# A change to a kernel

A Trainium2 kernel in Tile for eight cores. Each change is traced through the code before it is run; then its result is given, and at the end why.

## The inputs

From the reference program:

~~~python
D_MODEL = 1024
BATCH = 1
SEQ = 512
DEPTH = 1
DEC_BATCH = 1
DEC_SEQ = 1024
PAST_LEN = 128
HEAD_DIM = 64
HQ_A = 8
HKV_A = 2
H_B = 8
D_MIX = (HQ_A + H_B) * HEAD_DIM
SPLITS = (HQ_A * HEAD_DIM,
          HQ_A * HEAD_DIM + HKV_A * HEAD_DIM,
          HQ_A * HEAD_DIM + 2 * HKV_A * HEAD_DIM,
          HQ_A * HEAD_DIM + 2 * HKV_A * HEAD_DIM + H_B * HEAD_DIM,
          HQ_A * HEAD_DIM + 2 * HKV_A * HEAD_DIM + 2 * H_B * HEAD_DIM)
D_IN = HQ_A * HEAD_DIM + 2 * HKV_A * HEAD_DIM + 3 * H_B * HEAD_DIM
WINDOW = 128
BLK = 128
ROPE_THETA = 500000.0
ROT_DIM = HEAD_DIM // 4
GRID_W = 64
NA_ROWS = 8
NA_COLS = 16
NA_QROWS = 2
N_COLBLK = GRID_W // NA_COLS
KEY_COLS = 2 * NA_COLS
N_EXPERTS = 16
CAP_FACTOR = 2
D_EXPERT = 2 * D_MODEL
RMS_EPS = 1e-6
NEG_INF = -1e30
kernel_name = "hymba_window_natten_ec_moe_encoder"
_drawn_inputs = setup_float32
def setup_float32(seed: int = 0) -> dict:
    key = jax.random.key(0)
    ks = jax.random.split(key, 16)
    f32 = jnp.float32
    nrm = lambda k, shape, s: jax.random.normal(k, shape, f32) * s
    return {
        "x_prompt": nrm(ks[0], (BATCH, SEQ, D_MODEL), 1.0),
        "x_sample": nrm(ks[1], (DEC_BATCH, DEC_SEQ, D_MODEL), 1.0),
        "g_attn": 1.0 + nrm(ks[2], (DEPTH, D_MODEL), 0.01),
        "w_in": nrm(ks[3], (DEPTH, D_MODEL, D_IN), D_MODEL ** -0.5),
        "g_out_a": 1.0 + nrm(ks[4], (DEPTH, HQ_A * HEAD_DIM), 0.01),
        "g_out_b": 1.0 + nrm(ks[5], (DEPTH, H_B * HEAD_DIM), 0.01),
        "sink_a": nrm(ks[6], (DEPTH, HQ_A), 0.5),
        "rpb_b": nrm(ks[7], (DEPTH, H_B, 2 * NA_ROWS - 1, 2 * NA_COLS - 1), 0.1),
        "w_out": nrm(ks[8], (DEPTH, D_MIX, D_MODEL), D_MIX ** -0.5),
        "g_ffn": 1.0 + nrm(ks[9], (DEPTH, D_MODEL), 0.01),
        "w_router": nrm(ks[10], (DEPTH, D_MODEL, N_EXPERTS), D_MODEL ** -0.5),
        "w_gate": nrm(ks[11], (DEPTH, N_EXPERTS, D_MODEL, D_EXPERT), D_MODEL ** -0.5),
        "w_up": nrm(ks[12], (DEPTH, N_EXPERTS, D_MODEL, D_EXPERT), D_MODEL ** -0.5),
        "w_down": nrm(ks[13], (DEPTH, N_EXPERTS, D_EXPERT, D_MODEL), D_EXPERT ** -0.5),
        "g_final": 1.0 + nrm(ks[14], (D_MODEL,), 0.01),
    }
def setup_float32(seed=0):
    import zlib
    import numpy as np
    out = dict(_drawn_inputs(seed))
    spreads = {}
    factors = {'g_attn': 3.62,
     'g_out_a': 7.271,
     'g_out_b': 17.638,
     'sink_a': 64.0,
     'g_ffn': 6.211,
     'g_final': 32.886}
    for name, (base, spread) in spreads.items():
        noise = np.random.default_rng([zlib.crc32(name.encode()), seed]).standard_normal(out[name].shape)
        drawn = base * np.exp(spread * noise) if base else spread * noise
        out[name] = __import__('jax').numpy.asarray(drawn.astype(out[name].dtype))
    for name, factor in factors.items():
        out[name] = (out[name] * factor).astype(out[name].dtype)
    return out
def setup_inputs():
    return {k: jnp.asarray(v).astype(jnp.bfloat16) for k, v in setup_float32(0).items()}
~~~

## The kernel

This version passes the check below. Parts that the changes do not touch are left out, as marked.

~~~python
import numpy as np
import concourse.bass as bass
from concourse import mybir
BF = mybir.dt.bfloat16
FH = mybir.dt.float16
F32 = mybir.dt.float32
I32 = mybir.dt.int32
AF = mybir.ActivationFunctionType
ALU = mybir.AluOpType
AX = mybir.AxisListType
NEG = -1e30
EPS = 1e-6
CH = ("core_a", "core_b", "hbm")
GROUPS = [list(range(8))]
# ... lines 15 to 24 left out
def _consts():
# ... lines 26 to 41 left out
        for cc in range(64):
            J[g * 64 + 63 - cc, g * 64 + cc] = 1.0
    c["flip"] = J
    cm = np.zeros((128, 64))
# ... lines 46 to 49 left out
        cm[q] = NEG
        cm[q, cs:cs + 16] = 0.0
        rm[q, 8 if g == 0 else 0] = NEG
    c["colm"] = cm
    c["rowm"] = rm
    names, offs, parts, o = list(c), {}, [], 0
    for n in names:
        offs[n] = (o, c[n].shape[1])
        parts.append(c[n])
        o += c[n].shape[1]
    big = np.concatenate(parts, axis=1).astype(np.float32)
# ... lines 61 to 64 left out
    ib = np.concatenate([np.repeat(rs, 2, axis=1), rp], axis=1).astype(np.int32)
    tokid = np.broadcast_to(np.arange(1024)[None, :], (128, 1024)).astype(np.float32)
# ... lines 67 to 69 left out
    cs_, sn_ = np.cos(ang), np.sin(ang)
    cst = np.concatenate([np.concatenate([cs_, cs_], 0), np.concatenate([sn_, sn_], 0)], axis=1).astype(np.float32)
    return big, offs, fbig, ib, tokid, cst
def kernel(tc, ins, outs):
    nc = tc.nc
    big, offs, fbig, ibig, tokid_np, cst = _consts()
    d_big = nc.inline_tensor(big, name="cbig")
    d_f = nc.inline_tensor(fbig, name="cf")
    d_i = nc.inline_tensor(ibig, name="ci")
    d_t = nc.inline_tensor(tokid_np, name="ctok")
    d_cs = nc.inline_tensor(cst, name="ccs")
    pad = nc.dram_tensor("rpbpad", [1, 1024], BF)
    hd = {"p": nc.dram_tensor("hdp", [512, 1024], FH), "s": nc.dram_tensor("hds", [1024, 1024], FH)}
    SY, DA = mybir.DependencyClass.Sync, mybir.DependencyReason.DATA
    import contextlib
    es = contextlib.ExitStack()
    with es:
        cp = es.enter_context(tc.sbuf_pool(name="const", bufs=1))
# ... lines 88 to 93 stand in the diff
            return ps.tile([128, 512 if dt == F32 else 1024], dt, name=tag, tag=tag, bufs=2 if tag == "tb" else 1)
        def coll(out, in_, pattern, kind, stream=None):
            with tc.collective(replica_groups=GROUPS, shared_outs=[out], sems=1, stream=stream) as cc:
# ... lines 97 to 104 stand in the diff
        nc.scalar.preload_act_table_set("natural_log_exp_and_others")
        def pace(inst, mark):
# ... lines 107 to 114 stand in the diff
        iota, iota64 = CF[:, 128:129], CF[:, 129:130]
        ident_t = cp.tile([128, 128], BF, name="ident")
        identh = cp.tile([128, 128], FH, name="identh")
        nc.vector.tensor_copy(identh[:], identf)
        nc.vector.tensor_copy(ident_t[:], identf)
        ident = ident_t[:]
        ones = cp.tile([128, 128], BF, name="ones")
        nc.gpsimd.memset(ones[:], 1.0)
        gload = cp.tile([16, 128], BF, name="gload")
        nc.scalar.dma_start(out=gload[0:8, :], in_=ins["g_attn"][0].rearrange("(k p) -> k p", p=128))
        nc.scalar.dma_start(out=gload[8:16, 0:64], in_=ins["g_out_a"][0].rearrange("(k p) -> k p", p=64))
        nc.scalar.dma_start(out=gload[8:16, 64:128], in_=ins["g_out_b"][0].rearrange("(k p) -> k p", p=64))
        eps = cp.tile([128, 1], F32, name="eps")
        nc.vector.memset(eps[:], EPS)
# ... lines 129 to 153 stand in the diff
        nc.vector.tensor_copy(gT[:], gps[:, 0:16])
        def rstd_of(ssq, n, scale):
            ln = sp.tile([128, 1], F32, name="ln")
            r = sp.tile([128, 1], F32, name="rstd")
            ACT(out=ln[:n], in_=ssq, func=AF.Ln, bias=eps[:n], scale=scale)
            ACT(out=r[:n], in_=ln[:n], func=AF.Exp, scale=-0.5)
# ... lines 160 to 184 stand in the diff
            nc.sync.dma_start(out=T[g * 64:(g + 1) * 64], in_=src)
        sink = cp.tile([128, 1], BF, name="sink")
        nc.sync.dma_start(out=sink[:], in_=ins["sink_a"][0:1, 0:1].broadcast_to([128, 1]))
        CI = cp.tile([128, 24], I32, name="CI")
        gffn = cp.tile([128, 1024], BF, name="gffn")
# ... lines 190 to 196 stand in the diff
            if ch == 0:
                return xall["p"][:, k, :, :]
            return xall["s"][:, 4 * (ch - 1):4 * ch, k, :]
        qmarks = []
        def qkv(ch):
            o = ch * 512
            pq = pst("tb")
            for k in range(8):
                mm(pq[:], wi[:, k, 0:128], xrhs(ch, k), start=(k == 0), stop=(k == 7))
            ACT(out=qA[0:64, o:o + 512], in_=pq[0:64], func=AF.Copy, scale=0.125)
            TS(out=qB[64:128, o:o + 512], in0=pq[64:128], scalar1=0.125, scalar2=None, op0=ALU.mult)
            yield
            pk = pst("tb")
            for k in range(8):
# ... lines 211 to 218 stand in the diff
                mm(rp[:], cc_["rot"], dst[:, o:o + 512], start=True, stop=True)
                TT(out=t1[:, a], in0=rp[0:16], in1=CS[:, 1, o:o + 512], op=ALU.mult)
            yield
            TT(out=QK[0:16, :, o:o + 512], in0=t1[:], in1=t2[:], op=ALU.add)
            for half in range(2):
                pv = pst("tb")
                for i2 in range(2):
                    i = half * 2 + i2
                    for k in range(8):
                        if ch == 0:
                            l = xall["p"][:, k, 2 * i:2 * i + 2, :].rearrange("p a t -> p (a t)")
                        else:
                            l = xall["s"][:, 4 * (ch - 1) + i, k, :]
                        mm(pv[:, i2 * 128:(i2 + 1) * 128], l, wi[:, k, 256:384], start=(k == 0), stop=(k == 7))
                nc.vector.tensor_copy(vS[:, 4 * ch + 2 * half:4 * ch + 2 * half + 2, :], pv[:, 0:256].rearrange("p (a t) -> p a t", a=2))
                yield
        def drain(g):
            for _ in g:
                pass
# ... lines 238 to 246 stand in the diff
                         (gfin[:], ins["g_final"].rearrange("(a d) -> a d", a=1).broadcast_to([128, 1024])),
# ... lines 248 to 255 stand in the diff
                if mark is not None:
                    pace(i, mark)
        def load_gu(e, which, q, mark=None):
            t = wtile()
            w = ins["w_gate" if which == 0 else "w_up"][0, e, :, q * 512:(q + 1) * 512].rearrange("(k p) f -> p k f", p=128)
            wsplit(t, lambda h_: w[:, 4 * h_:4 * h_ + 4, :], 4, mark)
            return t
        def load_d(e, q, pool=None, mark=None):
            t = wtile(pool)
            w = ins["w_down"][0, e, q * 512:(q + 1) * 512, :].rearrange("(k p) d -> p k d", p=128)
            wsplit(t, lambda h_: w[:, 2 * h_:2 * h_ + 2, :], 2, mark)
            return t
        W = {}
# ... lines 269 to 280 stand in the diff
            nm, n, nb, tb, vb = ("p", idx, 4, 0, 0) if idx < 4 else ("s", idx - 4, 8, 512, 4)
            rows = nb * 2
            q0 = tb + n * 128
            lo, hi = max(0, n - 1), min(nb - 1, n + 1)
            NA = (hi - lo + 1) * 128
            r0 = 2 * n
            if rows > 8 and 4 <= r0 <= rows - 6:
                ks, nk, bias = r0 - 4, 9, Ti[:, :, :]
            else:
                ks = 0 if r0 < 4 or rows == 8 else rows - 8
                st = ks - r0 + 7
                nk, bias = 8, T[:, st:st + 8, :]
            k0 = tb + ks * 64
            d = nk - 8
            s_ = psc()
            if d:
                mm(s_[:, 448:512], qB[:, q0:q0 + 128], kT[:, k0:k0 + 64], start=True, stop=False)
                mm(s_[:, 448:512], cc_["flip"], bias[:, 0, :], start=False, stop=True)
            mm(s_[:, 0:NA], qA[:, q0:q0 + 128], kT[:, tb + lo * 128: tb + lo * 128 + NA], start=True, stop=False)
            if n > 0:
                mm(s_[:, 0:128], ident, cc_["mprev"], start=False, stop=False)
            if n < nb - 1:
                mm(s_[:, NA - 128:NA], ident, cc_["mnext"], start=False, stop=False)
            mm(s_[:, NA:NA + 1], ident, sink[:], start=False, stop=True)
            mm(s_[:, 512:1024], qB[:, q0:q0 + 128], kT[:, k0 + d * 64:k0 + d * 64 + 512], start=True, stop=False)
            mm(s_[:, 512:1024], cc_["flip"], bias[:, d:d + 8, :], start=False, stop=True)
            NB = nk * 64
            g = idx // 4
            if idx % 4 == 0:
                grp[g] = dict(den=sp.tile([128, 2, 4], F32, name="den"))
            den = grp[g]["den"]
            mA = sp.tile([128, 1], F32, name="mA", bufs=3)
            mB = sp.tile([128, 1], F32, name="mB", bufs=3)
            nc.vector.tensor_reduce(out=mA[:], in_=s_[:, 0:NA + 1], axis=AX.X, op=ALU.max, negate=True)
            nc.vector.tensor_reduce(out=mB[:], in_=s_[:, 1024 - NB:1024], axis=AX.X, op=ALU.max, negate=True)
            PA = sp.tile([128, 385], FH, name="PA", bufs=3)
            ACT(out=PA[:, 0:NA + 1], in_=s_[:, 0:NA + 1], func=AF.Exp, bias=mA[:], accum_out=den[:, 0, idx % 4:idx % 4 + 1])
            PB = PBs[idx % NPB]
            attn_marks.append(ACT(out=PB[:, 0:NB], in_=s_[:, 1024 - NB:1024], func=AF.Exp, bias=mB[:], accum_out=den[:, 1, idx % 4:idx % 4 + 1]))
            return dict(g=g, idx=idx, PA=PA, PB=PB, tA=NA // 128, tB=4 + d, lo=lo, ks=ks, vb=vb)
        def tail(b):
            tA, tB = b["tA"], b["tB"]
            pt_ = pst("ta", FH)
            for i in range(tA):
                nc.tensor.transpose(pt_[:, i * 128:(i + 1) * 128], b["PA"][:, i * 128:(i + 1) * 128], identh[:])
            PT = sp.tile([128, 1024], FH, name="PT", bufs=3)
            w = (tA + tB) * 128
            for i in range(tB):
                j = tA + i
                nc.tensor.transpose(pt_[:, j * 128:(j + 1) * 128], b["PB"][:, i * 128:(i + 1) * 128], identh[:])
            if b["idx"] % 2:
                nc.vector.tensor_copy(PT[:, 0:w], pt_[:, 0:w])
            else:
                ACT(out=PT[:, 0:w], in_=pt_[:, 0:w], func=AF.Copy)
            b["PT"] = PT
        def pv(b):
            tA, tB, PT, g = b["tA"], b["tB"], b["PT"], grp[b["g"]]
            i4 = b["idx"] % 4
            if i4 == 0:
                g["po"] = pst("po")
            po = g["po"]
            c0 = i4 * 128
            for i in range(tA):
                mm(po[:, c0:c0 + 64], PT[:, i * 128:(i + 1) * 128], vS[:, b["vb"] + b["lo"] + i, 0:64], start=(i == 0), stop=(i == tA - 1))
            for i in range(tB):
                j = tA + i
                mm(po[:, c0 + 64:c0 + 128], PT[:, j * 128:(j + 1) * 128], vS[:, b["vb"] + b["ks"] // 2 + i, 64:128], start=(i == 0), stop=(i == tB - 1))
            if i4 == 3:
                rd = sp.tile([128, 2, 4], F32, name="rd")
                nc.vector.reciprocal(rd[:], g["den"][:])
                ob = sp.tile([128, 4, 2, 64], FH, name="ob", bufs=1)
                TT(out=ob[:], in0=po[:].rearrange("p (n a d) -> p n a d", n=4, a=2),
                   in1=rd[:].rearrange("p a n -> p n a").unsqueeze(3).broadcast_to([128, 4, 2, 64]), op=ALU.mult)
                g["ob"] = ob
        def gfinish(gi):
            ob = grp[gi]["ob"]
            ot = pst("ta", FH)
            for i in range(4):
                nc.tensor.transpose(ot[:, i * 128:(i + 1) * 128], ob[:, i].rearrange("p a d -> p (a d)"), identh[:])
            dst = oT["p"][:].rearrange("p a t -> p (a t)") if gi == 0 else oT["s"][:, (gi - 1) * 4:gi * 4, :].rearrange("p a t -> p (a t)")
            ACT(out=dst, in_=ot[:, 0:512], func=AF.Copy)
        x2, hh, res = {}, {}, {}
        def post(nm):
# ... lines 364 to 374 stand in the diff
                mm(pn[:, 0:n], bones[:], sq[:, k, :], start=(k == 0), stop=(k == 7))
            lnt = sp.tile([128, 128], F32, name="lnt", bufs=1)
            rsb = sp.tile([128, 128], FH, name="rsb", bufs=1)
            ACT(out=lnt[:, 0:n], in_=pn[:, 0:n], func=AF.Ln, bias=eps[:], scale=1.0 / 512)
            ACT(out=rsb[:, 0:n], in_=lnt[:, 0:n], func=AF.Exp, scale=-0.5)
# ... lines 380 to 393 stand in the diff
            ssq = sp.tile([128, 1], F32, name="ssq")
            TT(out=ssq[:n], in0=ss2[:n, 0:1], in1=ss2[:n, 1:2], op=ALU.add)
            r = rstd_of(ssq[:n], n, 1.0 / 1024)
            h = cp.tile([n, 1024], FH, name="h" + nm)
            for c in range(2):
                cs_ = slice(c * 512, (c + 1) * 512)
                STT(out=h[:, cs_], in0=x2_[:, cs_], scalar=r[:n], in1=gffn[:n, cs_], op0=ALU.mult, op1=ALU.mult)
            x2[nm], hh[nm] = x2_, h
            yield
            hp = cp
            hT = sp.tile([128, 8, 128], FH, name="hT", bufs=1)
            for c in range(2):
                tp = pst("tb", FH)
# ... lines 407 to 409 left out
                if nm == "p":
# ... lines 411 to 416 left out
            yield
            pl = pst("tb")
            for k in range(8):
                mm(pl[:, 0:16], hT[:, k, :], wr[:, k, :], start=(k == 0), stop=(k == 7))
            lm = sp.tile([128, 1], F32, name="lm")
            nc.vector.tensor_reduce(out=lm[:], in_=pl[:, 0:16], axis=AX.X, op=ALU.max, negate=True)
            ex = sp.tile([128, 8, 2], F32, name="ex")
            sm = sp.tile([128, 1], F32, name="sm")
            ACT(out=ex[:].rearrange("p a b -> p (a b)"), in_=pl[:, 0:16], func=AF.Exp, bias=lm[:], accum_out=sm[:])
            rs_ = sp.tile([128, 1], F32, name="rs_")
            nc.vector.reciprocal(rs_[:], sm[:])
            ne = 1 if nm == "p" else 2
            af = cp.tile([128, 8, ne], F32, name="af" + nm)
            ao = cp.tile([128, 8, ne], F32, name="ao" + nm)
            if nm == "s":
                TS(out=af[:], in0=ex[:], scalar1=rs_[:], scalar2=None, op0=ALU.mult)
            else:
                for e in range(2):
                    pr = slice(e * 64, (e + 1) * 64)
                    TS(out=af[pr], in0=ex[pr, :, e:e + 1], scalar1=rs_[pr], scalar2=None, op0=ALU.mult)
            coll(ao[:], af[:], "R p S e -> S p R e", "rearrange", nm)
            coll(hd[nm][:], h[:], "R p f -> S (R p) f", "repeat", "h" + nm)
            yield
            yield
            key = cp.tile([128, 8, ne], F32, name="key" + nm)
            TS(out=key[:], in0=ao[:], scalar1=1e-30, scalar2=None, op0=ALU.max)
            kf = key[:].rearrange("p a b -> p (a b)").bitcast(I32)
            km = STT(out=kf, in0=kf, scalar=-1024, in1=CI[:, 16:24] if nm == "p" else CI[:, 0:16], op0=ALU.bitwise_and, op1=ALU.bitwise_or)
            if nm == "p":
                yield from rank_p(key)
# ... lines 447 to 459 stand in the diff
                    kk = c * 4 + k
                    nc.tensor.transpose(tp[:, k * 128:(k + 1) * 128], gx[:, kk * 128:(kk + 1) * 128], identh[:])
                src = tp[:, 0:512].rearrange("p (k t) -> p k t", k=4)
                if c == 0:
                    nc.vector.tensor_copy(xe[:, 0:4, :], src)
                else:
# ... lines 466 to 472 stand in the diff
                    pr = slice(q * 64, (q + 1) * 64)
                    nc.tensor.transpose(kr[pr, i * 64:(i + 1) * 64], key[pr, i, 0:1].broadcast_to([64, 64]), identf[pr, pr])
            ACT(out=krs, in_=kr[:], func=AF.Copy)
# ... lines 476 to 482 stand in the diff
                    yield
            sj = sp.tile([128, 512], FH, name="sj", bufs=1)
            ixf = sp.tile([128, 2], F32, name="ixf")
# ... lines 486 to 502 stand in the diff
                    for i in range(4):
                        nc.tensor.transpose(kr[:, i * 128:(i + 1) * 128], key[:, half * 4 + i, e:e + 1].broadcast_to([128, 128]), identf)
                    ACT(out=krs[e][:, half * 512:(half + 1) * 512], in_=kr[:], func=AF.Copy)
            rk = [psc(), psc()]
            sgn = []
            def count(e, i, g, last):
# ... lines 509 to 519 stand in the diff
            def index(e, sc0, sc1):
                sj = sp.tile([128, 512], FH, name="sj", bufs=1)
                ixf = sp.tile([128, 2], F32, name="ixf")
                for half, sc in ((0, sc0), (1, sc1)):
                    hs = slice(half * 512, (half + 1) * 512)
# ... lines 525 to 540 stand in the diff
                count(1, 4 + i, sgn[i], i == 3)
# ... lines 542 to 644 stand in the diff
                for f in range(16):
# ... lines 646 to 670 stand in the diff
        nc.vector.tensor_copy(yp[:, 0:512], tp[:, 0:512])
# ... lines 672 to 691 stand in the diff
                pd = pst("tb")
                pds.append(pd)
                for f in range(16):
                    c0 = (f % 4) * 1024 + q * 256
                    mm(pd[:, 0:256], hid[e][:, f, 64:192], W["d", e, f // 4][:, c0:c0 + 256], start=(f == 0), stop=(f == 15))
            qs = slice(q * 256, (q + 1) * 256)
            nc.vector.tensor_copy(ys[0][:, qs], pds[0][:, 0:256])
            ACT(out=ys[1][:, qs], in_=pds[1][:, 0:256], func=AF.Copy)
        def S(q):
            qs = slice(q * 256, (q + 1) * 256)
            Y = YQ[q % 2]
            for g in range(2):
                s_ = psc()
                for i4 in range(4):
                    i = g * 4 + i4
                    for e in range(2):
                        mm(s_[:, i4 * 256:(i4 + 1) * 256], res["Cs", e][:, i * 128:(i + 1) * 128], ys[e][:, qs], start=(e == 0), stop=(e == 1))
                nc.vector.tensor_copy(Y[:, g * 4:g * 4 + 2, :], s_[:, 0:512].rearrange("p (i d) -> p i d", i=2))
                ACT(out=Y[:, g * 4 + 2:g * 4 + 4, :], in_=s_[:, 512:1024].rearrange("p (i d) -> p i d", i=2), func=AF.Copy)
            coll(YI[q], Y[:], "R p S f -> S p R f", "rearrange", ("s", "hs")[q % 2])
        def R(q):
            qs = slice(q * 256, (q + 1) * 256)
            pz = pst("ta")
            for i in range(8):
                mm(pz[:, 0:256], ident, YI[q][:, i, :], start=(i == 0), stop=(i == 7))
            z = x2["s"][:, qs]
            TT(out=z, in0=pz[:, 0:256], in1=z, op=ALU.add)
            ACT(out=jk[:, qs], in_=z, func=AF.Square, accum_out=sss[:, q:q + 1])
        def Sp():
            for g in range(4):
                s_ = psc()
                for d2 in range(2):
                    d = g * 2 + d2
                    mm(s_[:, d2 * 512:(d2 + 1) * 512], yp[:, d * 128:(d + 1) * 128], res["Cp", 0][:], start=True, stop=True)
                nc.vector.tensor_copy(Yp[:, g * 2, :], s_[:, 0:512])
                ACT(out=Yp[:, g * 2 + 1, :], in_=s_[:, 512:1024], func=AF.Copy)
            coll(Ypi, Yp.rearrange("p k (s t) -> p k s t", s=8), "R p k S t -> S p R k t", "rearrange", "p")
        def Rp():
            ssp = sp.tile([128, 2], F32, name="ss2")
            z = x2["p"]
            for c in range(2):
# ... lines 733 to 736 left out
                cs_ = slice(c * 512, (c + 1) * 512)
# ... lines 738 to 759 left out
~~~

## The check

Each version is built for the chip and then run in the instruction-level simulator with its race detector on. The run must end, and the outputs must be finite and agree with the reference within bounds. A version can fail by a data race, a semaphore race, a deadlock, NaN or inf, wrong values, a read of memory that it has not written, or a refusal by the build. The simulator fills memory that was never written with NaN and refuses most reads of bytes that still belong to an earlier tile. Tile gives a tile its slot at its first write; tiles of one tag take their slots in the order in which the code first writes them, while other ready work may be reordered; a deadlock over slots is found when the kernel is built.

## Change 1, to the kernel above

~~~diff
--- before.py
+++ after.py
@@ -88,6 +88,9 @@
         wp = es.enter_context(tc.sbuf_pool(name="wring", bufs=8))
         ps = es.enter_context(tc.psum_pool(name="ps", bufs=1))
         sp = es.enter_context(tc.sbuf_pool(name="small", bufs=2))
+        bg = es.enter_context(tc.sbuf_pool(name="big", bufs=1))
+        def B(shape, dt, name, off, bufs=1):
+            return bg.tile(shape, dt, name=name, tag=name, offset=int(off * 1024), bufs=bufs)
         def psc(dt=F32):
             return ps.tile([128, 1024 if dt == F32 else 2048], dt, name="sc", tag="sc", bufs=2)
         def pst(tag, dt=F32):
@@ -97,8 +100,6 @@
                 (r,) = cc.sems
                 inc = cc.remote_dma_broadcast_einops(out, in_, remote_sem=r, **{kind: pattern})
                 cc.wait_inc(r, inc, acquire=[out])
-        ET = mybir.EngineType
-        es.enter_context(tc.manual_schedule(engines={ET.PE, ET.Activation, ET.DVE, ET.SP}))
         mm = nc.tensor.matmul
         TT, TS, STT = nc.vector.tensor_tensor, nc.vector.tensor_scalar, nc.vector.scalar_tensor_tensor
         ACT = nc.scalar.activation
@@ -107,8 +108,8 @@
             tc.add_manual_dep(inst.ins, mark.ins.name, mybir.DependencyInfo(SY, DA), reason="pace")
         xs = cp.tile([128, 1024], BF, name="xs")
         xp = cp.tile([64, 1024], BF, name="xp")
+        nc.sync.dma_start(out=xs[:], in_=ins["x_sample"][0])
         nc.sync.dma_start(out=xp[:], in_=ins["x_prompt"][0])
-        nc.sync.dma_start(out=xs[:], in_=ins["x_sample"][0])
         CF = cp.tile([128, 132], F32, name="CF")
         nc.scalar.dma_start(out=CF[:], in_=d_f[:])
         identf = CF[:, 0:128]
@@ -129,25 +130,23 @@
         zt = cp.tile([1, 1024], BF, name="zt")
         nc.vector.memset(zt[:], 0.0)
         nc.sync.dma_start(out=pad[:], in_=zt[:])
-        ees = contextlib.ExitStack()
-        early = ees.enter_context(tc.sbuf_pool(name="early", bufs=1))
         pid = nc.sync.partition_id()
         kvh = pid // 4
-        wi = early.tile([128, 8, 384], BF, name="wi")
+        wi = B([128, 8, 384], BF, "wi", 24)
         wsrc = ins["w_in"][0].rearrange("(k p) e -> p k e", p=128)
         for j, (base, idx) in enumerate([(0, pid), (768, pid), (512, kvh), (1280, pid), (640, kvh), (1792, pid)]):
             nc.sync.dma_start(out=wi[:, :, j * 64:(j + 1) * 64], in_=wsrc[:, :, bass.ds(idx * 64 + base, 64)])
         nc.sync.dma_start(out=pad[0:1, 128:128 + 465], in_=ins["rpb_b"][0, 0:1].rearrange("a r c -> a (r c)"))
-        C = early.tile([128, big.shape[1]], BF, name="C")
-        CS = early.tile([16, 2, 1536], BF, name="CS")
+        C = B([128, big.shape[1]], BF, "C", 72)
+        CS = B([16, 2, 1536], BF, "CS", 30)
         cc_ = {n: C[:, o:o + w] for n, (o, w) in offs.items()}
         bones = cp.tile([128, 128], BF, name="bones")
-        QK = early.tile([128, 2, 1536], FH, name="QK")
+        QK = B([128, 2, 1536], FH, "QK", 60)
         qA, kT = QK[:, 0, :], QK[:, 1, :]
-        qB = early.tile([128, 1536], FH, name="qB")
+        qB = B([128, 1536], FH, "qB", 66)
         nc.vector.memset(qA[64:128, :], 0.0)
         nc.vector.memset(qB[0:64, :], 0.0)
-        vS = early.tile([128, 12, 128], FH, name="vS")
+        vS = B([128, 12, 128], FH, "vS", 69)
         gps = pst("ta", BF)
         nc.tensor.transpose(gps[:, 0:16], gload[0:16, :], ident[0:16, 0:16])
         gT = cp.tile([128, 16], F32, name="gT")
@@ -160,25 +159,25 @@
             return r
         xall = {}
         tmark = None
-        for nm, xt, n in (("p", xp, 64), ("s", xs, 128)):
-            junk = early.tile([128, 1024], BF, name="junk", tag="junk")
+        for nm, xt, n in (("s", xs, 128), ("p", xp, 64)):
+            junk = B([128, 1024], BF, "junk", 90)
             ssq = sp.tile([128, 1], F32, name="ssq")
             ACT(out=junk[:n], in_=xt[:], func=AF.Square, accum_out=ssq[:n])
             r = rstd_of(ssq[:n], n, 1.0 / 1024)
-            xn = early.tile([128, 1024], FH, name="xn" + nm, tag="xm", bufs=2)
+            xn = B([128, 1024], FH, "xm", 86, 2)
             TS(out=xn[:n], in0=xt[:], scalar1=r[:n], scalar2=None, op0=ALU.mult)
             tp = pst("tb", FH)
             for k in range(8):
                 nc.tensor.transpose(tp[:, k * n:(k + 1) * n], xn[:n, k * 128:(k + 1) * 128], identh[:n, :n])
-            xT = early.tile([128, 8, n], FH, name="xT" + nm)
+            xT = B([128, 8, n], FH, "xT" + nm, 36 if nm == "s" else 38)
             tmark = TT(out=xT[:], in0=tp[:, 0:8 * n].rearrange("p (k t) -> p k t", k=8),
                        in1=gT[:, 0:8].unsqueeze(2).broadcast_to([128, 8, n]), op=ALU.mult)
-            xa = early.tile([128, 8, 8, n], FH, name="xa" + nm)
+            xa = B([128, 8, 8, n], FH, "xa" + nm, 0 if nm == "s" else 16)
             coll(xa[:], xT[:], "R p k t -> S p k R t" if nm == "p" else "R p k t -> S p R k t", "repeat", nm)
             xall[nm] = xa
         nc.gpsimd.dma_start(out=C[:], in_=d_big[:])
         nc.gpsimd.dma_start(out=CS[:], in_=d_cs[:].rearrange("p (a t) -> p a t", a=2))
-        T = early.tile([128, 16, 64], BF, name="T")
+        T = B([128, 16, 64], BF, "T", 74)
         pt = pad[:, :]
         for g in range(2):
             src = bass.AP(tensor=pt.tensor, offset=pt.offset + 128 - 31 * g - 48, ap=[[1, 64], [31, 16], [1, 64]])
@@ -190,7 +189,7 @@
         gfin = cp.tile([128, 1024], BF, name="gfin")
         wr = cp.tile([128, 8, 16], BF, name="wr")
         tokid = cp.tile([128, 1024], FH, name="tokid")
-        wo = early.tile([128, 8, 1024], BF, name="wo")
+        wo = B([128, 8, 1024], BF, "wo", 44)
         woh = wo[:].bitcast(FH)
         wos = ins["w_out"][0].rearrange("(a r p) d -> a p r d", a=2, p=64)
         def xrhs(ch, k):
@@ -211,8 +210,8 @@
                 mm(pk[:], wi[:, k, 128:256], xrhs(ch, k), start=(k == 0), stop=(k == 7))
             qmarks.append(ACT(out=kT[:, o:o + 512], in_=pk[:], func=AF.Copy))
             yield
-            t1 = sp.tile([16, 2, 512], FH, name="rt1", bufs=1)
-            t2 = sp.tile([16, 2, 512], FH, name="rt2", bufs=1)
+            t1 = B([16, 2, 512], FH, "rt1", 39)
+            t2 = B([16, 2, 512], FH, "rt2", 41)
             nc.gpsimd.tensor_tensor(out=t2[:], in0=QK[0:16, :, o:o + 512], in1=CS[:, 0, o:o + 512].unsqueeze(1).broadcast_to([16, 2, 512]), op=ALU.mult)
             for a, dst in ((0, qA), (1, kT)):
                 rp = pst("tb")
@@ -238,9 +237,8 @@
         def step(g, k=1):
             for _ in range(k):
                 next(g, None)
-        drain(qkv(0))
         TT(out=T[:], in0=T[:], in1=cc_["colm"].unsqueeze(1).broadcast_to([128, 16, 64]), op=ALU.add)
-        Ti = early.tile([128, 9, 64], BF, name="Ti")
+        Ti = B([128, 9, 64], BF, "Ti", 76)
         TT(out=Ti[:], in0=T[:, 3:12, :], in1=cc_["rowm"].unsqueeze(2).broadcast_to([128, 9, 64]), op=ALU.add)
         for dst, src in ((wo[0:64], wos[0]), (wo[64:128], wos[1]), (CI[:], d_i[:]),
                          (gffn[:], ins["g_ffn"][0:1, :].broadcast_to([128, 1024])),
@@ -248,8 +246,10 @@
                          (wr[:], ins["w_router"][0].rearrange("(k p) e -> p k e", p=128))):
             pace(nc.sync.dma_start(out=dst, in_=src), tmark)
         widx = [0]
-        def wtile(pool=None):
-            return (pool or wp).tile([128, 4096], BF, name="w", tag="w")
+        def wtile(d0=None):
+            if d0:
+                return B([128, 4096], BF, "wd0", 44, 4)
+            return wp.tile([128, 4096], BF, name="w", tag="w")
         def wsplit(out, src, kk, mark):
             for hh_ in range(2):
                 i = nc.sync.dma_start(out=out[:, hh_ * 2048:(hh_ + 1) * 2048], in_=src(hh_))
@@ -269,12 +269,12 @@
         NPB = 3
         PBs = []
         for i in range(NPB):
-            pb = early.tile([128, 640], FH, name=f"PB{i}")
+            pb = B([128, 640], FH, f"PB{i}", 78 + 1.25 * i)
             nc.gpsimd.memset(pb[:, 576:640], 0.0)
             PBs.append(pb)
-        pace(nc.gpsimd.dma_start(out=tokid[:], in_=d_t[:]), qmarks[0])
+        pace(nc.gpsimd.dma_start(out=tokid[:], in_=d_t[:]), tmark)
         nc.vector.tensor_copy(bones[:], cc_["bones"])
-        oT = {"p": early.tile([128, 8, 64], FH, name="oTp"), "s": early.tile([128, 8, 128], FH, name="oTs")}
+        oT = {"p": B([128, 8, 64], FH, "oTp", 84), "s": B([128, 8, 128], FH, "oTs", 82)}
         attn_marks = []
         grp = {}
         def scores(idx):
@@ -364,11 +364,11 @@
             n = 64 if nm == "p" else 128
             N = 8 * n
             xt = xp if nm == "p" else xs
-            mT = early.tile([128, 1024], FH, name="mT" + nm, tag="xm", bufs=2)[:, 0:8 * n].rearrange("p (k t) -> p k t", k=8)
+            mT = B([128, 1024], FH, "xm", 86, 2)[:, 0:8 * n].rearrange("p (k t) -> p k t", k=8)
             coll(mT, oT[nm][:], "R p S t -> S p R t", "rearrange", nm)
             yield
             yield
-            sq = early.tile([128, 1024], BF, name="sq" + nm, tag="junk")[:, 0:8 * n].rearrange("p (k t) -> p k t", k=8)
+            sq = B([128, 1024], BF, "junk", 90)[:, 0:8 * n].rearrange("p (k t) -> p k t", k=8)
             TT(out=sq, in0=mT, in1=mT, op=ALU.mult)
             pn = pst("tb")
             for k in range(8):
@@ -380,14 +380,14 @@
             TT(out=mT, in0=mT, in1=rsb[:, 0:n].unsqueeze(1).broadcast_to([128, 8, n]), op=ALU.mult)
             yield
             x2_ = cp.tile([n, 1024], F32, name="x2" + nm)
-            junk = early.tile([128, 1024], BF, name="junk", tag="junk")
+            junk = B([128, 1024], BF, "junk", 90)
             ss2 = sp.tile([128, 2], F32, name="ss2")
             for c in range(2):
                 py = pst("tb")
                 cs_ = slice(c * 512, (c + 1) * 512)
                 for k in range(8):
                     mm(py[:n], mT[:, k, :], woh[:, k, cs_], start=(k == 0), stop=(k == 7))
-                TT(out=x2_[:, cs_], in0=py[:n], in1=xt[:, cs_], op=ALU.add)
+                res["x2" + nm] = TT(out=x2_[:, cs_], in0=py[:n], in1=xt[:, cs_], op=ALU.add)
                 ACT(out=junk[:n, cs_], in_=x2_[:, cs_], func=AF.Square, accum_out=ss2[:n, c:c + 1])
                 if c == 0:
                     yield
@@ -434,8 +434,12 @@
                 for e in range(2):
                     pr = slice(e * 64, (e + 1) * 64)
                     TS(out=af[pr], in0=ex[pr, :, e:e + 1], scalar1=rs_[pr], scalar2=None, op0=ALU.mult)
-            coll(ao[:], af[:], "R p S e -> S p R e", "rearrange", nm)
-            coll(hd[nm][:], h[:], "R p f -> S (R p) f", "repeat", "h" + nm)
+            with tc.collective(replica_groups=GROUPS, shared_outs=[ao[:], hd[nm][:]], sems=2, stream=nm) as cc:
+                ra, rh = cc.sems
+                ia = cc.remote_dma_broadcast_einops(ao[:], af[:], remote_sem=ra, rearrange="R p S e -> S p R e")
+                ih = cc.remote_dma_broadcast_einops(hd[nm][:], h[:], remote_sem=rh, repeat="R p f -> S (R p) f")
+                cc.wait_inc(ra, ia, acquire=[ao[:]])
+                cc.wait_inc(rh, ih, acquire=[hd[nm][:]])
             yield
             yield
             key = cp.tile([128, 8, ne], F32, name="key" + nm)
@@ -447,13 +451,13 @@
             else:
                 res["keymark"] = km
                 yield from rank_s(key)
-        def gather(nm, e, ix, pool, **kw):
-            gx = pool.tile([128, 1024], FH, name="gx" + nm, **kw)
+        def gather(nm, e, ix):
+            gx = B([128, 1024], FH, "xm", 86, 2) if nm == "p" else B([128, 1024], FH, "gxs", 20, 2)
             nc.gpsimd.indirect_dma_start(out=gx[:], out_offset=None, in_=hd[nm][:],
                                          in_offset=bass.IndirectOffsetOnAxis(ap=ix[:, :1], axis=0))
             return gx
-        def xe_of(nm, e, gx, pool):
-            xe = pool.tile([128, 8, 128], FH, name="xe" + nm + str(e), bufs=1)
+        def xe_of(nm, e, gx):
+            xe = cp.tile([128, 8, 128], FH, name="xep") if nm == "p" else B([128, 8, 128], FH, f"xes{e}", 24 + 2 * e)
             for c in range(2):
                 tp = pst("tb", FH)
                 for k in range(4):
@@ -466,7 +470,7 @@
                     ACT(out=xe[:, 4:8, :], in_=src, func=AF.Copy)
             res["xe" + nm, e] = xe
         def rank_p(key):
-            krs = early.tile([128, 1024], BF, name="krsp", tag="junk")[:].bitcast(F32)
+            krs = B([128, 1024], BF, "junk", 90)[:].bitcast(F32)
             kr = pst("tb")
             for i in range(8):
                 for q in range(2):
@@ -476,7 +480,7 @@
             yield
             rk = pst("tb")
             for i in range(8):
-                G = early.tile([128, 512], BF, name="G", bufs=3)
+                G = B([128, 512], BF, "Gp", 76, 3)
                 TS(out=G[:], in0=krs, scalar1=key[:, i, 0:1], scalar2=None, op0=ALU.is_lt)
                 mm(rk[:], bones[:], G[:], start=(i == 0), stop=(i == 7))
                 if i % 3 == 2:
@@ -486,17 +490,16 @@
             STT(out=sj[:], in0=rk[:], scalar=iota64, in1=tokid[:, 0:512], op0=ALU.is_equal, op1=ALU.mult, accum_out=ixf[:, 0:1])
             ix = sp.tile([128, 1], I32, name="ix")
             nc.vector.tensor_copy(ix[:], ixf[:, 0:1])
-            gx = gather("p", 0, ix, early, tag="xm", bufs=2)
+            gx = gather("p", 0, ix)
             cm = cp.tile([128, 512], BF, name="Cp0")
             STT(out=cm[:], in0=rk[:], scalar=iota64, in1=krs, op0=ALU.is_equal, op1=ALU.mult)
             res["Cp", 0] = cm
             yield
             yield
-            xe_of("p", 0, gx, cp)
+            xe_of("p", 0, gx)
             yield
         def rank_s(key):
-            t2 = pools["t2"]
-            krs = [t2.tile([128, 1024], F32, name=f"krs{e}") for e in range(2)]
+            krs = [B([128, 1024], F32, f"krs{e}", 4 * e) for e in range(2)]
             for e in range(2):
                 for half in range(2):
                     kr = pst("tb")
@@ -509,11 +512,11 @@
                 for half in range(2):
                     mm(rk[e][:, half * 512:(half + 1) * 512], ones[:], g[:, half * 512:(half + 1) * 512], start=(i == 0), stop=last)
             for i in range(4, 8):
-                g = t2.tile([128, 1024], BF, name="Sg", bufs=4)
+                g = B([128, 1024], BF, "Sg", 8, 4)
                 ACT(out=g[:], in_=krs[1][:], func=AF.Sign, scale=-1.0, bias=key[:, i, 1:2])
                 sgn.append(g)
             for i in range(8):
-                g = t2.tile([128, 1024], BF, name="G", bufs=2)
+                g = B([128, 1024], BF, "Gs", 16, 2)
                 TS(out=g[:], in0=krs[0][:], scalar1=key[:, i, 0:1], scalar2=None, op0=ALU.is_lt)
                 count(0, i, g, i == 7)
             ixs = []
@@ -525,16 +528,16 @@
                     STT(out=sj[:], in0=rk[e][:, hs], scalar=sc, in1=tokid[:, hs], op0=ALU.is_equal, op1=ALU.mult, accum_out=ixf[:, half:half + 1])
                 ix = sp.tile([128, 1], I32, name="ix")
                 TT(out=ix[:], in0=ixf[:, 0:1], in1=ixf[:, 1:2], op=ALU.add)
-                return gather("s", e, ix, t2, bufs=2)
+                return gather("s", e, ix)
             def weigh(e, sc0, sc1):
-                cm = late.tile([128, 1024], BF, name=f"Cs{e}", bufs=1)
+                cm = B([128, 1024], BF, f"Cs{e}", 28 + 2 * e)
                 for half, sc in ((0, sc0), (1, sc1)):
                     hs = slice(half * 512, (half + 1) * 512)
                     STT(out=cm[:, hs], in0=rk[e][:, hs], scalar=sc, in1=krs[e][:, hs], op0=ALU.is_equal, op1=ALU.mult)
                 res["Cs", e] = cm
             gx0 = index(0, iota, iota)
             for i in range(4):
-                g = t2.tile([128, 1024], BF, name="G", bufs=2)
+                g = B([128, 1024], BF, "Gs", 16, 2)
                 TS(out=g[:], in0=krs[1][:], scalar1=key[:, i, 1:2], scalar2=2.0, op0=ALU.is_lt, op1=ALU.mult)
                 count(1, i, g, False)
             for i in range(4):
@@ -542,103 +545,68 @@
             gx1 = index(1, CF[:, 130:131], CF[:, 131:132])
             weigh(0, iota, iota)
             yield
-            xe_of("s", 0, gx0, late)
+            xe_of("s", 0, gx0)
             yield
             weigh(1, CF[:, 130:131], CF[:, 131:132])
-            xe_of("s", 1, gx1, late)
-        def gu_p0():
-            pg, pu = psc(), psc()
-            for q in range(4):
-                for a, pp in ((0, pg), (1, pu)):
-                    for f in range(4):
-                        for k in range(8):
-                            c0 = k * 512 + f * 128
-                            o0 = (q * 4 + f) * 64
-                            mm(pp[:, o0:o0 + 64], W[0, a, q][:, c0:c0 + 128], res["xep", 0][:, k, 0:64], start=(k == 0), stop=(k == 7))
-                    yield
-            res["gu0"] = (pg, pu)
-        def act_p0():
-            pg, pu = res["gu0"]
-            for half in range(2):
-                hs = slice(half * 512, (half + 1) * 512)
-                sg = late.tile([128, 512], F32, name="sg", bufs=2)
-                ACT(out=sg[:], in_=pg[:, hs], func=AF.Silu)
-                TT(out=hid[0][:, half * 8:half * 8 + 8, 0:64], in0=sg[:].rearrange("p (f t) -> p f t", f=8),
-                   in1=pu[:, hs].rearrange("p (f t) -> p f t", f=8), op=ALU.mult)
-        pools = {}
-        fill = qkv(1)
-        chain = None
-        blk = []
-        def close(i):
-            pv(blk[i])
-            if i % 4 == 3:
-                gfinish(blk[i]["g"])
-        for idx in range(12):
-            blk.append(scores(idx))
-            if idx in (1, 2):
-                for k in range(idx * 4 - 4, idx * 4):
-                    TS(out=woh[:, k, :], in0=wo[:, k, :], scalar1=gT[:, 8 + k:9 + k], scalar2=None, op0=ALU.mult)
-            if idx > 0:
-                tail(blk[idx - 1])
-            if idx == 4:
-                fill = qkv(2)
-            step(fill, 2 if idx < 4 else 3)
-            if idx > 1:
-                close(idx - 2)
-                if idx == 5:
-                    chain = post("p")
-            if idx == 3 or idx == 5:
-                drain(fill)
-            if chain is not None:
-                step(chain, 2 if idx > 5 else 1)
-            if idx < 8:
-                W[0, idx % 2, idx // 2] = load_gu(0, idx % 2, idx // 2, attn_marks[idx])
-        close(10)
-        tail(blk[11])
-        step(chain, 1)
-        close(11)
-        schain = post("s")
-        step(schain)
-        drain(chain)
-        f0 = gu_p0()
-        step(f0, 2)
-        step(schain, 2)
-        step(f0, 1)
-        step(schain, 2)
-        step(f0, 2)
-        step(schain)
-        step(f0)
-        ees.close()
-        late = es.enter_context(tc.sbuf_pool(name="late", bufs=4, reuse_waits="tile"))
-        tes = contextlib.ExitStack()
-        pools["t2"] = tes.enter_context(tc.sbuf_pool(name="tmp", bufs=1, reuse_waits="tile"))
-        step(schain)
-        hid = [late.tile([128, 16, 192], BF, name=f"hid{e}", bufs=1) for e in range(2)]
-        drain(f0)
-        act_p0()
-        step(schain, 2)
-        for q in range(4):
-            W["d", 0, q] = load_d(0, q, late, res["keymark"])
-        drain(schain)
-        tes.close()
-        late2 = es.enter_context(tc.sbuf_pool(name="late2", bufs=1, reuse_waits="tile"))
-        for q in range(4):
+            xe_of("s", 1, gx1)
+        def wscale():
+            for k in range(8):
+                TS(out=woh[:, k, :], in0=wo[:, k, :], scalar1=gT[:, 8 + k:9 + k], scalar2=None, op0=ALU.mult)
+        def attention(idx):
+            b = scores(idx)
+            tail(b)
+            pv(b)
+            if idx % 4 == 3:
+                gfinish(b["g"])
+        drain(qkv(1))
+        drain(qkv(2))
+        for idx in range(4, 12):
+            attention(idx)
+            W[0, idx % 2, (idx - 4) // 2] = load_gu(0, idx % 2, (idx - 4) // 2, attn_marks[-1])
+            if idx == 5:
+                wscale()
+            if idx == 8:
+                drain(qkv(0))
+        sch, pch = post("s"), post("p")
+        step(sch)
+        attention(0)
+        step(sch, 2)
+        attention(1)
+        step(sch)
+        attention(2)
+        step(sch, 2)
+        attention(3)
+        step(sch, 2)
+        step(pch, 4)
+        drain(sch)
+        drain(pch)
+        hid = [B([128, 16, 192], BF, f"hid{e}", 32 + 6 * e) for e in range(2)]
+        def silu_mul(s_, e, f0, nf, t0, nt):
+            w = nf * nt
+            sg = B([128, 512], F32, "sg", 94, 2)
+            ACT(out=sg[:, 0:w], in_=s_[:, 0:w], func=AF.Silu)
+            TT(out=hid[e][:, f0:f0 + nf, t0:t0 + nt], in0=sg[:, 0:w].rearrange("p (f t) -> p f t", f=nf),
+               in1=s_[:, 512:512 + w].rearrange("p (f t) -> p f t", f=nf), op=ALU.mult)
+        def gate_up(e, q, f0, nf, x, t0, nt):
             s_ = psc()
             for a in range(2):
-                for f in range(4):
+                for f in range(nf):
                     for k in range(8):
-                        c0 = k * 512 + f * 128
-                        o0 = a * 512 + f * 128
-                        mm(s_[:, o0:o0 + 128], W[0, a, q][:, c0:c0 + 128], res["xes", 0][:, k, :], start=(k == 0), stop=(k == 7))
-            sg = late.tile([128, 512], F32, name="sg", bufs=2)
-            ACT(out=sg[:], in_=s_[:, 0:512], func=AF.Silu)
-            TT(out=hid[0][:, q * 4:q * 4 + 4, 64:192], in0=sg[:].rearrange("p (f t) -> p f t", f=4),
-               in1=s_[:, 512:1024].rearrange("p (f t) -> p f t", f=4), op=ALU.mult)
+                        c0 = k * 512 + (f0 + f) * 128
+                        o0 = a * 512 + f * nt
+                        mm(s_[:, o0:o0 + nt], W[e, a, q][:, c0:c0 + 128], x[:, k, 0:nt], start=(k == 0), stop=(k == 7))
+            silu_mul(s_, e, q * 4 + f0, nf, t0, nt)
+        for q in range(4):
+            W["d", 0, q] = load_d(0, q, True, res["x2p"])
+        for q in range(4):
+            gate_up(0, q, 0, 4, res["xes", 0], 64, 128)
+        for q in range(4):
+            gate_up(0, q, 0, 4, res["xep", 0], 0, 64)
             W[1, 0, q], W[1, 1, q] = load_gu(1, 0, q), load_gu(1, 1, q)
-        x1 = late2.tile([128, 8, 192], FH, name="x1", bufs=1)
+        x1 = B([128, 8, 192], FH, "x1", 79)
         nc.gpsimd.tensor_copy(x1[:, :, 0:64], res["xep", 0][:, :, 64:128])
         nc.gpsimd.tensor_copy(x1[:, :, 64:192], res["xes", 1][:])
-        yT = late2.tile([128, 8, 128], BF, name="yT", bufs=1)
+        yT = B([128, 8, 128], BF, "yT", 82)
         def down_p(e):
             pd = pst("po")
             for d in range(8):
@@ -646,25 +614,15 @@
                     c0 = (f % 4) * 1024 + d * 128
                     mm(pd[:, d * 64:(d + 1) * 64], W["d", e, f // 4][:, c0:c0 + 128], hid[e][:, f, 0:64], start=(f == 0), stop=(f == 15))
             nc.vector.tensor_copy(yT[:, :, e * 64:(e + 1) * 64], pd[:].rearrange("p (d t) -> p d t", d=8))
+        down_p(0)
         for q in range(4):
             for fh in range(2):
-                s_ = psc()
-                for a in range(2):
-                    for f in range(2):
-                        for k in range(8):
-                            c0 = k * 512 + (fh * 2 + f) * 128
-                            o0 = a * 512 + f * 192
-                            mm(s_[:, o0:o0 + 192], W[1, a, q][:, c0:c0 + 128], x1[:, k, :], start=(k == 0), stop=(k == 7))
-                sg = late.tile([128, 512], F32, name="sg", bufs=2)
-                ACT(out=sg[:, 0:384], in_=s_[:, 0:384], func=AF.Silu)
-                f0_ = q * 4 + fh * 2
-                TT(out=hid[1][:, f0_:f0_ + 2, :].rearrange("p a t -> p (a t)"), in0=sg[:, 0:384], in1=s_[:, 512:896], op=ALU.mult)
+                gate_up(1, q, fh * 2, 2, x1, 0, 192)
             W["d", 1, q] = load_d(1, q)
-            if q == 0:
-                down_p(0)
+        es.enter_context(tc.manual_schedule(engines={mybir.EngineType.PE, mybir.EngineType.Activation, mybir.EngineType.DVE}))
         nc.scalar.preload_act_table_set("natural_log_exp_and_others")
         down_p(1)
-        yp = late2.tile([128, 1024], BF, name="yp", bufs=1)
+        yp = B([128, 1024], BF, "yp", 84)
         tp = pst("ta", BF)
         for d in range(8):
             nc.tensor.transpose(tp[:, d * 128:(d + 1) * 128], yT[:, d, :], ident)
@@ -672,20 +630,20 @@
         ACT(out=yp[:, 512:1024], in_=tp[:, 512:1024], func=AF.Copy)
         def fin(nm, z, ssq, n):
             r = rstd_of(ssq, n, 1.0 / 1024)
-            o = late2.tile([n, 1024], BF, name="o" + nm)
-            oall = late2.tile([128, 8, 1024], BF, name="oall" + nm, tag="oall", bufs=1)[0:n]
+            o = B([n, 1024], BF, "o" + nm, 92)
+            oall = B([128, 8, 1024], BF, "oall", 8)[0:n]
             dst = outs[0 if nm == "p" else 1][0].rearrange("(r p) f -> p r f", p=n)
             STT(out=o[:], in0=z, scalar=r[:n], in1=gfin[:n], op0=ALU.mult, op1=ALU.mult)
             coll(oall, o[:], "R p f -> S p R f", "repeat", nm)
             nc.sync.dma_start(out=dst, in_=oall)
-        ys = [late2.tile([128, 1024], BF, name=f"ys{e}", bufs=1) for e in range(2)]
-        YQ = [late2.tile([128, 8, 256], BF, name=f"YQ{q}", tag="YQ", bufs=2) for q in range(2)]
+        ys = [B([128, 1024], BF, f"ys{e}", 86 + 2 * e) for e in range(2)]
+        YQ = [B([128, 8, 256], BF, f"YQ{q}", 4 * q) for q in range(2)]
         Yp = wtile()[:].rearrange("p (k t) -> p k t", k=8)
         Ypi = wtile()[:].rearrange("p (r k t) -> p r k t", r=8, k=8)
         yi2 = [wtile() for _ in range(2)]
         YI = [yi2[q // 2][:, (q % 2) * 2048:(q % 2) * 2048 + 2048].rearrange("p (r f) -> p r f", r=8) for q in range(4)]
         sss = sp.tile([128, 4], F32, name="sss", bufs=1)
-        jk = late.tile([128, 512], F32, name="sg", bufs=2)[:].bitcast(BF)
+        jk = B([128, 1024], BF, "jk", 90)
         def D(q):
             pds = []
             for e in range(2):
~~~

### Trace

1. The diff, hunk by hunk.
 - New pool `bg` and helper `B(shape, dt, name, off, bufs)`: hand-placed SBUF tiles, tag = name.
 - `coll` is unchanged. The whole-kernel `manual_schedule` is removed and re-entered late without SP.
 - The x loads are swapped. `wi, C, CS, QK, qB, vS` move to offsets. The normalisation loop runs "s" then "p".
 - `T, wo, rt1, rt2, Ti, PB*, oT*, xm, junk` move. The `qkv(0)` drain moves. `wtile(True)` gives tag `wd0`. The tokid pace mark becomes `tmark`.
 - `post`: tiles from `B`, `res["x2"+nm]`, and one collective with two semaphores for `ao` and `hd`.
 - `rank_p`, `rank_s`, `gather`, `xe_of`, `weigh`: tiles from `B`.
 - The main sequence is rewritten: `attention`, `wscale`, `gate_up`, `silu_mul`; `down_p(0)` moves earlier.
 - Tail: `yp, o, oall, ys, YQ, jk` come from `B`.

2. Early address map, KiB per partition. `xas` 8·8·128·2 B = 16: 0–16. `xap` 8: 16–24. `wi` 8·384·2 = 6: 24–30. `CS` 2·1536·2 = 6: 30–36. `xTs` 36–38, `xTp` 38–39, `rt1` 39–41, `rt2` 41–43. `wo` 44–60, `QK` 60–66, `qB` 66–69, `vS` 69–72, `C` from 72, `T` 74–76, `Ti` 1152 B at 76, `PB0..2` at 78, 79.25, 80.5 ending 81.75, `oTs` 82–84, `oTp` 84–85, `xm` 2×2: 86–90, `junk` 90–92. Simultaneously live early tiles are disjoint, provided `C` is at most 1024 columns. Its full width is in left-out lines; the printed names use (flip, mprev, mnext, rot, bones, colm 64, rowm 9) total about 713 columns, 1426 B.

3. Late map. `krs` 0–8, `Sg` 8–16, `Gs` 16–20, `gxs` 20–24, `xes` 24–28, `Cs` 28–32, `hid` 6 each: 32–44, `wd0` 4×8: 44–76, `Gp` 3×1: 76–79, `x1` 3: 79–82, `yT` 82–84, `yp` 84–86, `ys` 86–90, `jk` 90–92, `o` 92–94, `sg` 94–98. `YQ` 0–8 and `oall` 8–24 come last. Late tiles live together are disjoint: `Cs` (28–32) survives to S(q), and `YQ`/`oall`, written last, lie below 24.

4. Does any late tile come before the last reader of what lies under it? `krs` over `xas`: readers are `qkv(1)`, `qkv(2)`, drained before attention 4. `Gs`, `gxs` over `xap`: reader `qkv(0)`, drained at idx 8, while rank_s runs only in `drain(sch)`. `xes`, `Cs` over `wi`, `CS`: again qkv. `hid` over `CS` and `rt`: same; over `xT`: its reader is the opening `coll` that sends it. All these are code-order earlier, so each overlap is a wait on an earlier release and points backward.

5. `wd0` is a plain HBM load and could be ready early. Its mark is `res["x2p"]`, overwritten per `c`, so c = 1 at the time of `load_d`. That add needs the prompt `woh` matmuls of c = 1, which need `mT` of p, hence attention 0–3. Sample readers of `wo`, `QK`, `vS` are not behind that mark, but they precede in code and their tiles were all first written before x2p, so the slot must wait for their release. No underlying tile is still waiting for its first write. Closed.

6. `Gp` over `Ti` and `PB0`: PB0's last reader is attention(3) (3 % 3 = 0), before `drain(pch)`. `x1` over PB1/PB2 is later still. `yT` over `oTs`, `yp` over `oTp`: the sends finished before the mixed rows existed downstream.

7. Generator counts. The yields in `post` are: two after the first collective, one after scaling `mT`, one at c = 0, one after `h`, one after `hT`, two after the `ao`/`hd` collective. For "s": 1, +2 = 3, +1 = 4, +2 = 6, +2 = 8. So rank_s starts in `drain(sch)`, after attention(3). Does `rk = [psc(), psc()]` starve scores? No scores follow; the next `psc` is `gate_up`, after `weigh(1)` frees both.

8. Single-buffer tags. `junk`: xn-s, xn-p, sq-s, junk-s (c = 0 by yield 4, c = 1 by yield 5), then `step(pch, 4)` writes sq-p and junk-p, then krsp. Each earlier one is finished in code before the next. `xm`: s, p, mTs, mTp, gxp; gxp takes mTs's slot, whose readers ended by sch yield 5. `hT`, `lnt`, `rsb`: sch is past yield 8 before pch reaches `hT`, and sch is past its `lnt`, `rsb` before pch starts. No cycle.

9. PSUM. In `attention(idx)` the order is `sc`, `ta`, `po`, then at idx % 4 == 3 `ta` in `gfinish`. `qkv(0)` at idx 8 uses `tb` while `po` of group 2 is open; different tags, so different banks. In `po`, each accumulation group is finished before the next starts, so the clearing of a bank's written bits that the Trainium skill's PSUM page describes for a first matmul harms no unfinished sum. `rank_p` holds one `tb` tile across `xe_of`, leaving the second slot to rotate.

10. Groups: idx 4–7 is g 1, 8–11 g 2, 0–3 g 0. `den` has two buffers; g 0 reuses g 1's after its reciprocal. `QK` columns 0–511 are written by `qkv(0)` before attention(0). `gate_up` and `post` read nothing unwritten.

11. Weight ring, 8 slots. Eight `load_gu(0)` at idx 4–11: (a, q) = (0,0), (1,0) … (0,3), (1,3). Each is read by the sample and prompt `gate_up(0, q)` before `load_gu(1, ·, q)`. The four `load_d(1)` follow `gate_up(1, q)`; four tail `wtile()` follow. 8 + 8 + 4 + 4 come out in ring order, and each wait names an earlier reader.

12. `gate_up` indices. Sample: `o0 = a*512 + f*128`, f to 3, ends 512. Prompt: f·64 + 64 ≤ 256, w = 256, `hid[..., 0:64]`. Expert 1: f·192 + 192 ≤ 384, `s_[:, 512:896]`; columns `(f0+f)*128` with f0 = 0 or 2, hid rows `q*4+f0`. All 16 rows and 192 columns are written, matching the removed loops. No matmul crosses a bank.

13. `down_p(0)` runs after all prompt trips and before expert 1: `hid[0][:, f, 0:64]`, `W["d",0,·]` and `po` are available.

14. Combined collective: `ra` and `rh` are separate semaphores with separate increments `ia`, `ih`, each awaited with its own `acquire`. `h` is written before `af`, so merging adds no cyclic wait. `gather` reads `hd` after `acquire=[hd[nm][:]]`. One semaphore per in-flight transfer is what the Trainium skill's DMA page advises. All cores run one program, so stream order agrees.

15. New operands: gpsimd copies into `x1` are SBUF to SBUF. `jk` is a BF tile of 1024 columns, indexed as before. `op` and `os` share offset 92; each is written, sent and released in turn, as is `oall`.

16. Space. Old peak: late (w 32, hid 12, Cs 4, xes 4, sg 4 = 56) plus late2 (x1 3, yT 2, yp 2, o 4, oall 16, ys 4, YQ 8 = 39) = 95 KiB, plus rt1/rt2 4 KiB in `small` = 99. New: 98 with rt inside. `cp` and `wp` do not grow, so the total shrinks by 1 KiB.

17. Late `manual_schedule`: PE, ACT and DVE follow code order in the tail, with lines 742–759 left out. The printed D, S, R bodies make the same slot requests as before; SP only has loads and stores to place.

18. Weighing. No printed line yields a race, a cycle or a wrong index. The riskiest access is the `wd0` load over `wo`, `QK`, `vS`, `C`, `T`, closed by `load_d(0, q, True, res["x2p"])` and the prior readers' releases. The remaining doubt is reordering among hand-placed tags and the unseen tail. Forecast: it passes.

Verdict before the run: it passes the check (chance of passing: 77 in 100).

### Result

The version passed the check.

## Why change 1 passed

A near version deadlocked:

~~~text
concourse.bass_interp.DeadlockException: Deadlock detected!
Tile w_1647 (needed by I-1648, InstDMACopy from kernel.py::255) is waiting for a slot of tag 'w' (without tag= or offset=, a tile's tag is its name) of pool 'wring' (bufs=8); all of that tag's slots are held by w_401, w_435, w_481, w_529, w_569, w_607, w_641, w_682.
Tile Gs_820 (needed by I-821, InstTensorScalarPtr from kernel.py::516) is waiting for a slot of tag 'Gs' (without tag= or offset=, a tile's tag is its name) of pool 'big' (bufs=2); live tiles on the bytes of that tag's free slots: xap_199.
If the tiles on a line above must be live at the same time, raise bufs= for their tag or give some of them another tag.
[cut]
~~~

From that version to this one:

~~~diff
--- before.py
+++ after.py
@@ -435,6 +435,10 @@
                     pr = slice(e * 64, (e + 1) * 64)
                     TS(out=af[pr], in0=ex[pr, :, e:e + 1], scalar1=rs_[pr], scalar2=None, op0=ALU.mult)
-            coll(ao[:], af[:], "R p S e -> S p R e", "rearrange", nm)
-            coll(hd[nm][:], h[:], "R p f -> S (R p) f", "repeat", "h" + nm)
+            with tc.collective(replica_groups=GROUPS, shared_outs=[ao[:], hd[nm][:]], sems=2, stream=nm) as cc:
+                ra, rh = cc.sems
+                ia = cc.remote_dma_broadcast_einops(ao[:], af[:], remote_sem=ra, rearrange="R p S e -> S p R e")
+                ih = cc.remote_dma_broadcast_einops(hd[nm][:], h[:], remote_sem=rh, repeat="R p f -> S (R p) f")
+                cc.wait_inc(ra, ia, acquire=[ao[:]])
+                cc.wait_inc(rh, ih, acquire=[hd[nm][:]])
             yield
             yield
@@ -562,9 +566,19 @@
             if idx == 5:
                 wscale()
-        drain(post("s"))
-        drain(qkv(0))
-        for idx in range(4):
-            attention(idx)
-        drain(post("p"))
+            if idx == 8:
+                drain(qkv(0))
+        sch, pch = post("s"), post("p")
+        step(sch)
+        attention(0)
+        step(sch, 2)
+        attention(1)
+        step(sch)
+        attention(2)
+        step(sch, 2)
+        attention(3)
+        step(sch, 2)
+        step(pch, 4)
+        drain(sch)
+        drain(pch)
         hid = [B([128, 16, 192], BF, f"hid{e}", 32 + 6 * e) for e in range(2)]
         def silu_mul(s_, e, f0, nf, t0, nt):
@@ -606,4 +620,5 @@
                 gate_up(1, q, fh * 2, 2, x1, 0, 192)
             W["d", 1, q] = load_d(1, q)
+        es.enter_context(tc.manual_schedule(engines={mybir.EngineType.PE, mybir.EngineType.Activation, mybir.EngineType.DVE}))
         nc.scalar.preload_act_table_set("natural_log_exp_and_others")
         down_p(1)
~~~

The easiest place to break is `B([128, 1024], BF, "Gs", 16, 2)` in `rank_s`. It takes KiB 16 to 20, inside `xap` at 16 to 24, whose readers are in `qkv(0)` through `xrhs(0, k)` and the V matmuls. `Gs` therefore needs every one of those reads finished first.

In the near version `drain(post("s"))`, which runs `rank_s` to its end, stood before `drain(qkv(0))`. The message reports the wait that follows: `Gs_820` waits, and the live tile on its bytes is `xap_199`. `qkv(0)` could not slip ahead, because its `pst("tb")` tiles come after those of `rank_s` and `xe_of`. Tiles of one tag are first written in code order, and the `tb` tile of `xe_of("s", 0, gx0)` needs the gather, hence the counts, hence `Gs`. The printed part of the message does not show that link; it follows from the tag-order rule and the code.

The `w_1647` line is likely downstream: the eight `w` slots are held by expert 0's gate and up tiles, whose `gate_up` reads wait for `xe`.

This version puts `drain(qkv(0))` at `if idx == 8:`, and `rank_s` starts only in `drain(sch)`, after eight steps of `sch`. The rule that decides is the slot and tag-order rule of the check, with the message. Tile finds such a cycle while building, so no program reaches a chip.

The trace in hindsight. The forecast was right. Step 4 decided it: `qkv(0)` is "drained at idx 8, while rank_s runs only in `drain(sch)`"; step 7's count of eight yields and eight steps supports it.

Step 9 is false in "`rank_p` holds one `tb` tile across `xe_of`": the last read of `rk` is the `STT` that writes `cm`, before `xe_of("p", 0, gx)`.

Step 8 is false in "`junk`: xn-s, xn-p": those tiles have tag `xm`; the first two holders of `junk` are the Square outputs.

Step 2's width of `C` was a guess, and step 17 rested on left-out lines. It also misnames them: the tail lines that the listing leaves out are 733 to 736 and 738 to 759, not only 742 to 759. The pass settles in the simulator the doubts about reordering and the unseen tail.

To carry over. When tiles are placed by hand over the bytes of earlier ones, list the last reader of each covered tile and check that it stands in the code before the new tile's first write and before any tile of a shared tag that depends on that write. Recheck this when a generator such as `post` is drained earlier or later.
